# A change to a kernel

A Trainium2 kernel in raw Bass for eight cores. Each change is traced through the code before it is run; then its result is given, and at the end why.

## The inputs

From the reference program:

~~~python
D_MODEL = 1024
BATCH = 1
SEQ = 512
DEPTH = 1
HEAD_DIM = 64
H_A = 4
H_B = 4
H_C = 4
KV_C = 2
H_D = 4
N_MIXERS = 4
D_MIX = HEAD_DIM * (H_A + H_B + H_C + H_D)
N_IN = 3 * HEAD_DIM * H_A + 3 * HEAD_DIM * H_B + HEAD_DIM * (H_C + 2 * KV_C) + 3 * HEAD_DIM * H_D + H_D
DILATED_GROUPS = ((128, 1), (512, 4), (2048, 16))
BAND_BLOCK = 128
MOBA_BLOCK = 256
MOBA_TOPK = 3
MOBA_Q_CHUNK = 128
SWA_WINDOW = 128
FOX_Q_BLOCK = 128
N_BUCKETS = 32
T5_MAX_DISTANCE = 2048
N_BIAS_HEADS = H_A + H_B + H_C
D_FF = -(-(8 * D_MODEL) // (3 * 256)) * 256
EPS = 1e-6
NEG = -1e30
SCALE = HEAD_DIM ** -0.5
kernel_name = 'hybrid_parallel_heads_dilated_moba_swa_fox'
_drawn_inputs = setup_inputs
def setup_inputs(seed: int = 0) -> dict:
    key = jax.random.key(seed)
    ks = jax.random.split(key, 13)
    nrm = jax.random.normal
    return {
        'x': nrm(ks[0], (BATCH, SEQ, D_MODEL), jnp.float32),
        'norm1_g': 1.0 + 0.1 * nrm(ks[1], (DEPTH, D_MODEL), jnp.float32),
        'w_in': nrm(ks[2], (DEPTH, D_MODEL, N_IN), jnp.float32) * D_MODEL ** -0.5,
        'f_bias': 2.0 + 0.5 * nrm(ks[3], (DEPTH, H_D), jnp.float32),
        'sinks': 0.5 * nrm(ks[4], (DEPTH, H_C), jnp.float32),
        'mix_norm_g': 1.0 + 0.1 * nrm(ks[5], (DEPTH, D_MIX), jnp.float32),
        'w_out': nrm(ks[6], (DEPTH, D_MIX, D_MODEL), jnp.float32) * D_MIX ** -0.5,
        'norm2_g': 1.0 + 0.1 * nrm(ks[7], (DEPTH, D_MODEL), jnp.float32),
        'w_gate': nrm(ks[8], (DEPTH, D_MODEL, D_FF), jnp.float32) * D_MODEL ** -0.5,
        'w_up': nrm(ks[9], (DEPTH, D_MODEL, D_FF), jnp.float32) * D_MODEL ** -0.5,
        'w_down': nrm(ks[10], (DEPTH, D_FF, D_MODEL), jnp.float32) * D_FF ** -0.5,
        'rel_bias': 0.5 * nrm(ks[11], (N_BUCKETS, N_BIAS_HEADS), jnp.float32),
        'final_g': 1.0 + 0.1 * nrm(ks[12], (D_MODEL,), jnp.float32),
    }
def setup_inputs(seed=0):
    import zlib
    import numpy as np
    out = dict(_drawn_inputs(seed))
    spreads = {}
    factors = {'sinks': 8.0}
    for name, (base, spread) in spreads.items():
        noise = np.random.default_rng([zlib.crc32(name.encode()), seed]).standard_normal(out[name].shape)
        drawn = base * np.exp(spread * noise) if base else spread * noise
        out[name] = __import__('jax').numpy.asarray(drawn.astype(out[name].dtype))
    for name, factor in factors.items():
        out[name] = (out[name] * factor).astype(out[name].dtype)
    return out
~~~

## The kernel

This version passes the check below. Parts that the changes do not touch are left out, as marked.

~~~python
from contextlib import ExitStack
import numpy as np
import concourse.bass as bass
from concourse import mybir
F32 = mybir.dt.float32
F32R = mybir.dt.float32r
ALU = mybir.AluOpType
ACT = mybir.ActivationFunctionType
P = 128
CORES = 8
SEQ = 512
OWN = SEQ // CORES
D_MODEL = 1024
HEAD_DIM = 64
N_BUCKETS = 32
T5_MAX_DISTANCE = 2048
D_FF = 2816
EPS = 1e-6
NEG = -1e30
SCALE = HEAD_DIM ** -0.5
LOWEST = -3.0e38
NT = SEQ // P
NK = D_MODEL // P
FC = D_FF // P
PAIRS = 8
GROUP_D, GROUP_C, GROUP_A, GROUP_B = range(4)
# ... lines 27 to 31 left out
GROUP_COLS = 4 * HEAD_DIM
HEADS_D = 4
V_COLS = GROUP_COLS + HEADS_D
C_KEYS = 256
ROW = SEQ + OWN
BIAS_HEADS = 12
BIAS_ROW = {GROUP_A: 0, GROUP_B: 4, GROUP_C: 8}
# ... lines 39 to 45 stand in the diff
PART_ROWS = P
HALF = SEQ // 2
OVER_X, OVER_W = 2 * NT, 2 * SPLIT
# ... lines 49 to 54 left out
SUM_COLS = 32
X_SLOTS = -(-NK * SEQ // PIECE)
PROJ_BANKS = (0, 1, 6)
FIRST_BANKS = (0, 1, 6, 2, 3, 4)
SCORE, TURN, VALUE = 2, 4, 7
def group_of(pair):
    return pair // 2
def head_of(pair, side):
    c = pair % 2
    return c + 2 * side if group_of(pair) == GROUP_C else 2 * c + side
# ... lines 65 to 67 left out
def seat_of(pair, side):
    return 1 - side if pair % 2 == 1 and group_of(pair) != GROUP_C else side
# ... lines 70 to 81 left out
PIECES = pieces()
PIECE_AT = {what: p for p, what in enumerate(PIECES)}
def is_split(p):
    return PIECES[p][0] in "kv"
SPLIT_PIECES = [p for p in range(len(PIECES)) if is_split(p)]
SPLIT_AT = {p: i for i, p in enumerate(SPLIT_PIECES)}
# ... lines 88 to 93 left out
def plan():
# ... lines 95 to 102 left out
    def step(*what):
        events.append(what)
# ... lines 105 to 137 left out
    def project_k(g, a):
# ... lines 139 to 147 left out
    def project_v(g, tiles):
        for t in tiles:
            project_tile(g, t)
            step("drain_v", g, t)
            if g == GROUP_B:
                for i in range(2):
                    free(AFTER_TILES[2 * t + i], ("tile", t))
            if t == NT - 1:
                for half in range(2):
                    use("v", g, half)
    def project_q(g):
        for half in range(2):
# ... lines 160 to 166 left out
        use("q", g, 1)
    def turn_q(g):
        job("turn_q", g)
# ... lines 170 to 177 stand in the diff
        for half in halves:
            step("out", n, half)
# ... lines 180 to 191 stand in the diff
    for half in range(2):
        split(2 + half)
        for k in range(half * NK // 2, (half + 1) * NK // 2):
# ... lines 195 to 204 left out
    for a in range(2):
        step("drain_k", GROUP_D, a)
    for t in range(NT):
        step("drain_v", GROUP_D, t)
# ... lines 209 to 213 left out
    job("project_k", GROUP_C, 0)
    spend("k", GROUP_C, 0)
    step("drain_k", GROUP_C, 0)
    use("v", GROUP_D, 1)
# ... lines 218 to 227 stand in the diff
    step("drain_turned_vc")
    project_k(GROUP_A, 1)
    scores(GROUP_D)
    exp(0)
    exp(1)
    project_v(GROUP_A, (0,))
    turn(0)
# ... lines 235 to 242 stand in the diff
    turn_mix(GROUP_D)
    project_k(GROUP_B, 1)
    project_q(GROUP_C)
    project_v(GROUP_B, (0,))
# ... lines 247 to 276 left out
    turn(6)
    turn(7)
    out(0, 0)
# ... lines 280 to 296 stand in the diff
        for n in (6, 7):
            out(n, half)
        step("keep_y", half)
    step("turn_y", 0)
    step("add_y", 0)
    for c in range(CHUNKS):
        for i, part in enumerate(TURNED_TILES):
# ... lines 304 to 314 left out
                step("norm_y")
            if c >= 1 and i == 1:
# ... lines 317 to 325 stand in the diff
        use("down", f, 0)
        if f == 2:
# ... lines 328 to 334 stand in the diff
        step("square_z", half)
    step("finish")
    assert [p for p in range(len(PIECES)) if WIDTHS[p] > NK * P and slot_of[p][0] >= RAW] == []
    assert sorted(used_at) == list(range(len(PIECES)))
    return events, jobs, slot_of, used_at
def band_constants():
# ... lines 341 to 346 left out
    onehot = (np.arange(N_BUCKETS)[:, None] == bucket).astype(np.float32)
    causal = dist >= 0
    bands = (dist <= 128).astype(int) + (dist % 4 == 0) + (dist % 16 == 0)
    add = np.zeros((BIAS_HEADS + 1, ROW), np.float32)
    add[0:4] = np.where(causal & (bands > 0), np.log(np.maximum(bands, 1)), NEG)
    add[4:8] = np.where(causal, 0.0, NEG)
    add[8:12] = np.where(causal & (dist < 128), 0.0, NEG)
    add[MASK_ROW] = np.where(causal, 0.0, NEG)
    return onehot, add
# ... lines 356 to 361 stand in the diff
        "ident": np.eye(P),
        "flip": (p[:, None] // OWN == p // OWN) & (p[:, None] % OWN == OWN - 1 - p % OWN),
        "fold": p[:, None] % OWN == p % OWN,
        "ones": np.ones((P, 1)),
        "pick": np.zeros((P, 2, P)),
    }
# ... lines 368 to 374 stand in the diff
def hybrid_layer(nc, x_turned, x_own, weights, vectors, consts, rel_bias, onehot, band_add, future, final_gain, out):
    EVENTS, JOBS, SLOT_OF, USED_AT = plan()
    LANDED_AT = [sum(slot == SLOT_OF[p][0] for slot, _ in SLOT_OF[2:p + 1]) for p in range(len(PIECES))]
    JOB_ORDER = list(JOBS)
    TURN_JOBS = [what for what in JOB_ORDER if what[0].startswith("turn")]
    bias_rows = nc.dram_tensor("bias_rows", (BIAS_HEADS, ROW), F32, kind="Internal")
    with ExitStack() as ctx:
        def sb(name, shape, dt=F32):
            return ctx.enter_context(nc.sbuf_tensor(name, shape, dt))
        def sem(name):
            return ctx.enter_context(nc.semaphore(name))
        raw = sb("raw", [P, RAW, PIECE])
        keys = sb("keys", [P, 4, SEQ])
# ... lines 388 to 391 left out
        q_rows = sb("q_rows", [P, P])
        q_turned = sb("q_turned", [P, PAIRS, OWN])
        bias = sb("bias", [P, 6, SEQ])
# ... lines 395 to 404 stand in the diff
        minus_half = sb("minus_half", [P, NT])
        mean = sb("mean", [P, NT])
        rstd = sb("rstd", [P, NT])
        rstd_q = sb("rstd_q", [P, 1])
# ... lines 409 to 426 stand in the diff
        keys_flat, vals_flat = flat(keys, P, 4 * SEQ), flat(vals, P, 2 * NT * V_COLS)
        squares = [bias[:, i, :] for i in range(6)] + [vals_flat[:, NT * V_COLS + i * SEQ:NT * V_COLS + (i + 1) * SEQ]
                                                       for i in range(2)]
        sums = probs[:, 2, :]
# ... lines 431 to 438 stand in the diff
        y = keys[:, 3, :]
        bias_flat = flat(bias, P, 6 * SEQ)
        hidden = bias_flat[:, 0:FC * OWN].rearrange("p (f t) -> p f t", t=OWN)
# ... lines 442 to 453 left out
        ps = ctx.enter_context(nc.psum_tensor("ps", [P, 8, SEQ], F32))
        x_landed = [sem(f"x_landed{k}") for k in range(NK)]
        slot_landed = [sem(f"slot_landed{i}") for i in range(SLOTS)]
        first_landed = [[sem(f"first_landed{p}_{half}") for half in range(2)] for p in range(2)]
        first_hi = [sem(f"first_hi{p}") for p in range(2)]
        first_lo = [sem(f"first_lo{p}") for p in range(2)]
        split_lo = [sem(f"split_lo{i}") for i in range(SPLIT)]
        vec_landed = sem("vec_landed")
# ... lines 462 to 468 stand in the diff
        x_hi = sem("x_hi")
        x_lo = sem("x_lo")
        x_own_kept = sem("x_own_kept")
        squared = sem("squared")
# ... lines 473 to 479 stand in the diff
        rstd_kept = sem("rstd_kept")
        v_tiles_done = sem("v_tiles_done")
# ... lines 482 to 488 left out
        gate_step = sem("gate_step")
        softplus_ready = sem("softplus_ready")
        table_done = sem("table_done")
        rows_ready = sem("rows_ready")
        rows_stored = sem("rows_stored")
        bias_landed = [sem(f"bias_landed{n}") for n in range(PAIRS)]
        bias_ready = sem("bias_ready")
        scores_ready = sem("scores_ready")
# ... lines 497 to 531 left out
        z_scaled = [sem(f"z_scaled{half}") for half in range(2)]
        out_stored = sem("out_stored")
        def as_f32(ap):
            return ap.bitcast(F32)
        def constant(name, parts=P):
            return const[0:parts, CONST_AT[name]:CONST_AT[name] + CONSTS[name]]
        def vector(name, i, parts=P):
            return vec[0:parts, VECTOR_AT[name] + i:VECTOR_AT[name] + i + 1]
        def bank_of(what):
            j = JOBS[what]
            return ps[:, FIRST_BANKS[j] if j < len(FIRST_BANKS) else PROJ_BANKS[j % 3], :]
# ... lines 543 to 582 left out
        def wait_split(eng, p):
            at = SPLIT_AT[p]
            eng.wait_ge(split_lo[at % SPLIT], at // SPLIT + 1)
        x_raw = [flat(raw, P, RAW * PIECE)[:, (RAW - X_SLOTS) * PIECE + k * SEQ:(RAW - X_SLOTS) * PIECE + (k + 1) * SEQ]
# ... lines 587 to 589 left out
        def side_rows(side):
            return slice(side * OWN, (side + 1) * OWN)
# ... lines 592 to 599 left out
        def y_bank(half):
            return ps[:, SCORE + half, 0:HALF]
        def turned_y_bank(half):
# ... lines 603 to 608 stand in the diff
            if group_of(n) == GROUP_C:
                return bias[:, 5, n % 2 * C_KEYS:(n % 2 + 1) * C_KEYS]
            return bias[:, {GROUP_D: 0, GROUP_A: 1 + n % 2, GROUP_B: 3 + n % 2}[group_of(n)], :]
# ... lines 612 to 622 left out
        def store(eng, half):
            cols = half_cols(half)
            for side in range(2):
                eng.dma_start(out[:, side * SEQ + cols.start:side * SEQ + cols.stop], z[side_rows(side), cols])\
                    .then_inc(out_stored, 16)
        def first_half(half):
            return slice(half * NK * P // 2, (half + 1) * NK * P // 2)
        def low_part(eng, p):
            at = SPLIT_AT[p]
# ... lines 632 to 634 left out
        block = ctx.enter_context(nc.Block())
        @block.sync
        def _(sp):
            def weights_of(p):
                return bass.AP(tensor=weights.tensor, offset=STARTS[p], ap=[[WIDTHS[p], P], [1, WIDTHS[p]]])
            def load(p):
                slot, held = SLOT_OF[p]
                if held[0] == "x":
                    sp.wait_ge(x_lo, NK)
                    sp.wait_ge(squared, NK)
                elif held[0] == "raw" and is_split(held[1]):
                    wait_split(sp, held[1])
                elif held[0] in ("raw", "split"):
                    sp.wait_ge(pieces_used, USED_AT[held[1]])
                elif held[0] == "tile":
                    wait_job(sp, ("project_v", GROUP_B, held[1]))
                elif held[0] == "scores":
                    sp.wait_ge(top_ready, PAIRS)
                elif held[0] == "values":
                    sp.wait_ge(values_ready, PAIRS)
                sp.dma_start(raw_piece(p), weights_of(p)).then_inc(slot_landed[slot], 16)
# ... lines 656 to 711 stand in the diff
                    pool.tensor_tensor(x_own_turned[:], as_f32(h[:, NT - 1, :, 0, OWN:]), as_f32(h[:, NT - 1, :, 1, OWN:]),
                                       ALU.add).then_inc(x_own_kept, 1)
                elif e[0] == "mean_squares":
# ... lines 715 to 722 stand in the diff
                elif e[0] == "norm_mix":
                    g = e[1]
                    pool.wait_ge(g_mean_ready, g + 1)
                    pool.tensor_tensor(g_rstd[:, g:g + 1], g_mean[:, g:g + 1], minus_half[:, 0:1],
                                       ALU.pow).then_inc(g_rstd_ready, 1)
                elif e[0] == "norm_y":
                    pool.wait_ge(y_mean_ready, 1)
                    pool.tensor_tensor(y_rstd[:], y_mean[:], minus_half[:, 0:1], ALU.pow).then_inc(y_rstd_ready, 1)
                elif e[0] == "finish":
                    pool.wait_ge(z_mean_ready, 1)
# ... lines 733 to 738 stand in the diff
                    at = SPLIT_AT[p]
                    wait_landed(act, p)
                    if at >= SPLIT:
                        act.wait_ge(pieces_used, USED_AT[SPLIT_PIECES[at - SPLIT]])
                    act.activation(w_hi[:, at % SPLIT, 0:WIDTHS[p]], raw_piece(p), ACT.Copy).then_inc(split_hi[at % SPLIT], 1)
                elif e[0] == "split_first":
                    _, p, half = e
# ... lines 746 to 749 left out
                elif e[0] == "split_x":
                    k = e[1]
                    act.wait_ge(x_landed[k], 16)
                    act.wait_ge(vec_landed, 16)
                    act.activation(h[:, :, k, 0, :], by_tiles(x_raw[k]), ACT.Copy, scale=vector("norm1", k)).then_inc(x_hi, 1)
# ... lines 755 to 764 left out
                elif e[0] == "drain_v":
                    _, g, t = e
# ... lines 767 to 807 left out
                elif e[0] == "mix":
# ... lines 809 to 811 left out
                    at = slice(n * HEAD_DIM, (n + 1) * HEAD_DIM)
                    if seat_of(n, 0) == 0:
                        act.activation(mix[:, at], value_bank(n), ACT.Copy, scale=inv[:, n:n + 1]).then_inc(mixed, 1)
                    else:
                        for side in range(2):
                            act.activation(mix[side_rows(side), at], value_bank(n)[side_rows(side), :], ACT.Copy,
                                           scale=inv[side_rows(1 - side), n:n + 1]).then_inc(mixed, 1)
# ... lines 819 to 836 stand in the diff
                    wait_job(act, what)
                    for a in range(2):
                        n = 2 * g + a
                        act.activation(mix_turned[:, n, :], bank_of(what)[:, a * OWN:(a + 1) * OWN], ACT.Copy,
                                       scale=vector("mix", n)).then_inc(mix_gained, 1)
# ... lines 842 to 846 left out
                elif e[0] == "square_y":
                    act.wait_ge(y_kept, 2)
                    for half in range(2):
                        act.activation(unread_z[half], y[:, half_cols(half)], ACT.Square,
                                       accum_out=y_squares[:, half:half + 1]).then_inc(y_squared, 1)
# ... lines 852 to 858 left out
                elif e[0] == "square_z":
                    half = e[1]
                    act.wait_ge(*z_done(half))
                    act.activation(unread_z[half], y_bank(half), ACT.Square,
                                   accum_out=z_squares[:, half:half + 1]).then_inc(z_squared, 1)
                elif e[0] == "finish":
# ... lines 865 to 867 left out
                    act.activation(z[:, cols], z_gained[:, cols], ACT.Copy, scale=z_rstd[:]).then_inc(z_scaled[0], 1)
                    act.wait_ge(z_scaled[0], 1)
                    store(act, 0)
# ... lines 871 to 876 stand in the diff
                elif e[0] == "split_first":
                    _, p, half = e
                    cols = first_half(half)
                    dve.wait_ge(first_hi[p] if half == 0 else split_hi[p], 1)
                    dve.tensor_tensor(w_lo[:, p, cols], raw_piece(p)[:, cols], as_f32(w_hi[:, p, cols]), ALU.subtract)\
                        .then_inc(first_lo[p] if half == 0 else split_lo[p], 1)
                elif e[0] == "split_x":
                    k = e[1]
# ... lines 885 to 890 stand in the diff
                elif e[0] == "drain_k":
                    _, g, a = e
                    what = ("project_k", g, a)
                    wait_job(dve, what)
                    dve.wait_ge(rstd_kept, 1)
# ... lines 896 to 902 stand in the diff
                        ins = dve.tensor_tensor(keys[:, 2 * (full(g) % 2) + a, :], bank_of(what), rstd_row[:], ALU.mult)
                    ins.then_inc(keys_ready, 1)
# ... lines 905 to 909 left out
                elif e[0] == "drain_turned_q":
# ... lines 911 to 913 left out
                    dve.tensor_copy(q_turned[:, 2 * g:2 * g + 2, :],
                                    bank_of(what)[:, 0:2 * OWN].rearrange("p (a c) -> p a c", c=OWN)).then_inc(queries_ready, 1)
                elif e[0] == "gates":
                    dve.wait_ge(gates_turned, 1)
# ... lines 918 to 931 stand in the diff
                        dve.tensor_tensor(rows[:, at:at + width], ps[0:BIAS_HEADS, table_bank(part), 0:width],
                                          rows[:, at:at + width], ALU.add).then_inc(rows_ready, 1)
                elif e[0] == "max":
                    n = e[1]
                    w = width_of(n)
                    dve.wait_ge(scores_ready, n + 1)
# ... lines 938 to 944 left out
                    dve.tensor_scalar(shift[:, n:n + 1], top[:, n:n + 1], -1.0, None, ALU.mult).then_inc(shift_ready, 1)
# ... lines 946 to 978 left out
                elif e[0] == "norm_y":
                    dve.wait_ge(y_folded, 1)
                    dve.tensor_scalar(y_mean[:], ps[:, VALUE, 0:1], 1.0 / D_MODEL, EPS, ALU.mult, ALU.add).then_inc(y_mean_ready, 1)
                elif e[0] == "drain_gu":
# ... lines 983 to 988 left out
                    dve.tensor_scalar(gu_rows[c % 2][:, 0:width], bank_of(what)[:, 0:width], y_rstd[:], None,
                                      ALU.mult).then_inc(gu_rows_ready, 1)
                elif e[0] == "gate":
                    c = e[1]
                    blocks, f = gu_width(c) // P, c * GU // P
                    dve.wait_ge(silu_ready, c + 1)
                    dve.tensor_tensor(hidden[:, f:f + blocks, :], gate_bank(c)[:, :, 1, :], silu[:, 0:blocks, :],
# ... lines 996 to 1002 stand in the diff
                    cols = half_cols(1)
                    dve.wait_ge(z_folded, 1)
                    dve.tensor_scalar(z_mean[:], ps[:, VALUE, 1:2], 1.0 / D_MODEL, EPS, ALU.mult, ALU.add).then_inc(z_mean_ready, 1)
                    dve.wait_ge(z_rstd_ready, 1)
                    dve.scalar_tensor_tensor(z[:, cols], y_bank(1), z_rstd[:], gain_rows[:, cols], ALU.mult,
                                             ALU.mult).then_inc(z_scaled[1], 1)
        @block.tensor
        def _(pe):
            ident, ones, flip, fold = (constant(name) for name in ("ident", "ones", "flip", "fold"))
# ... lines 1012 to 1017 stand in the diff
                pe.matmul(bank, a[0], b[0], start=first, stop=False)
                pe.matmul(bank, a[0], b[1], start=False, stop=False)
                return pe.matmul(bank, a[1], b[0], start=False, stop=last)
            def own_rows(bank, rows, low, high, start, stop):
                pe.matmul(bank[side_rows(0), :], rows, low, start=start, stop=stop)
                return pe.matmul(bank[side_rows(1), :], rows, high, start=start, stop=stop)
# ... lines 1024 to 1043 stand in the diff
                    pe.wait_ge(squared, NK)
                    pe.wait_ge(rows_ready, 2)
                    for k in range(NK):
                        part = slice(k % 4 * SUM_COLS, (k % 4 + 1) * SUM_COLS)
                        mm = pe.matmul(ps[part, TURN + 1, :], ones.broadcast_to([P, SUM_COLS]), squares[k], start=k < 4,
                                       stop=k >= 4)
                    mm.then_inc(squares_added, 1)
                elif e[0] == "mean_squares":
                    pe.wait_ge(sums_kept, 1)
                    for t in range(NT):
                        mm = pe.matmul(ps[:, VALUE, t:t + 1], sums[:, t * P:(t + 1) * P], ones, start=True, stop=True)
                    mm.then_inc(sums_turned, 1)
                elif e[0] == "spread_rstd":
                    pe.wait_ge(rstd_ready, 1)
                    for t in range(NT):
                        pe.transpose(ps[:, VALUE, t * P:(t + 1) * P], rstd[:, t:t + 1].broadcast_to([P, P]), ident)
# ... lines 1060 to 1067 stand in the diff
                    first = NT - C_KEYS // P if g == GROUP_C else 0
                    wait_bank(pe, e)
                    wait_split(pe, p)
                    for k in range(NK):
                        mm = thrice(bank_of(e)[:, 0:SEQ - first * P], weight(p, k * P, P), rows_of(k, first, NT), k == 0,
                                    k == NK - 1)
                    mm.then_inc(pieces_used, 1)
                elif e[0] == "project_v":
# ... lines 1076 to 1081 stand in the diff
                            wait_split(pe, p)
                        tile, w = rows_of(k, t), weight(p, k % 4 * cols, cols)
                        mm = thrice(bank_of(e)[:, 0:cols], tile, w, k == 0, k == NK - 1)
                        if t == NT - 1 and k % 4 == 3:
                            mm.then_inc(pieces_used, 1)
                    if t < NT - 1:
                        mm.then_inc(v_tiles_done, 1)
                elif e[0] == "project_q":
                    _, g, half = e
# ... lines 1091 to 1095 left out
                    for k in range(4 * half, 4 * half + 4):
                        low, high = (raw_piece(p)[:, k % 4 * GROUP_COLS + a * P:k % 4 * GROUP_COLS + (a + 1) * P] for a in range(2))
                        mm = own_rows(bank_of(what)[:, 0:P], x_own_turned[:, k, :], low, high, k == 0, k == NK - 1)
                    mm.then_inc(pieces_used, 1)
                elif e[0] == "turn_q":
# ... lines 1101 to 1103 left out
                    pe.matmul(bank_of(e)[:, 0:P], q_rows[:], flip, start=True, stop=True).then_inc(turns_done, 1)
                elif e[0] == "turn_vc":
                    wait_bank(pe, e)
                    pe.wait_ge(vc_ready, 1)
                    for t in range(C_KEYS // P):
                        mm = pe.transpose(bank_of(e)[:, t * P:(t + 1) * P], vals_c_turned[:, t * P:(t + 1) * P], ident)
                    mm.then_inc(turns_done, 1)
                elif e[0] == "gates":
                    pe.wait_ge(values_kept, NT)
                    for t in range(NT):
                        mm = pe.matmul(ps[0:HEADS_D, TURN, t * P:(t + 1) * P], vals[:, 0, t, GROUP_COLS:V_COLS], ident,
                                       start=True, stop=True)
# ... lines 1116 to 1121 stand in the diff
                elif e[0] == "scores":
                    g = e[1]
                    pe.wait_ge(queries_ready, g + 1)
# ... lines 1125 to 1131 stand in the diff
                        bank = ps[:, SCORE + n % 2, 0:width_of(n)]
                        k = keys_c if g == GROUP_C else keys[:, 2 * (full(g) % 2) + n % 2, :]
                        for side in range(2):
                            mm = pe.matmul(bank[side_rows(seat_of(n, side)), :], q_turned[side_rows(side), n, :],
                                           k[side_rows(side), :], start=True, stop=g != GROUP_D)
                        if g != GROUP_D:
# ... lines 1138 to 1144 stand in the diff
                    pe.wait_ge(exp_ready, n + 1)
                    if n >= 2:
                        pe.wait_ge(turned_kept, n - 1)
                    for t in range(width_of(n) // P):
                        ks = slice(t * P, (t + 1) * P)
                        mm = pe.transpose(ps[:, TURN + n % 2, ks], probs[:, n % 3, ks], ident)
                    mm.then_inc(turned, 1)
                elif e[0] == "values":
                    n = e[1]
                    g, tiles = group_of(n), width_of(n) // P
                    pe.wait_ge(turned_kept, n + 1)
                    pe.wait_ge(values_kept, values_count(g, 0 if g == GROUP_C else NT - 1))
                    if n >= 1:
                        pe.wait_ge(mixed, mixed_count(n - 1))
                    for t in range(tiles):
                        v = vals_c[:, t, :] if g == GROUP_C else vals[:, full(g) % 2, t, n % 2 * P:(n % 2 + 1) * P]
                        for side in range(2):
                            at = t * P + seat_of(n, side) * OWN
                            mm = pe.matmul(value_bank(n)[side_rows(side), :], probs_turned[:, n % 2, at:at + OWN],
# ... lines 1164 to 1170 left out
                elif e[0] == "turn_mix":
# ... lines 1172 to 1174 left out
                    for a in range(2):
                        for side in range(2):
                            half, n = side_rows(side), 2 * g + a
                            mm = pe.matmul(bank_of(e)[half, a * OWN:(a + 1) * OWN], mix[half, n * HEAD_DIM:(n + 1) * HEAD_DIM],
# ... lines 1179 to 1184 left out
                elif e[0] == "out":
                    _, n, half = e
# ... lines 1187 to 1192 left out
                    mm = own_rows(y_bank(half), mix_turned[:, n, :], w[:, cols], w[:, SEQ + cols.start:SEQ + cols.stop], n == 0,
# ... lines 1194 to 1257 left out
    for kind, at, part in PIECES:
# ... lines 1259 to 1286 left out
    x, norm1_g, w_in, f_bias, sinks, mix_norm_g, w_out, norm2_g, w_gate, w_up, w_down, rel_bias, final_g = arrays
    onehot, band_add = band_constants()
# ... lines 1289 to 1305 left out
        first = (c + 1) * OWN - SEQ
        turned = np.roll(x[0], -first, axis=0).T.reshape(NK, P, SEQ)
        future = np.where(np.arange(SEQ) + first < 0, NEG, 0.0).astype(np.float32)
# ... lines 1309 to 1317 left out
~~~

## The check

Each version is built for the chip and then run in the instruction-level simulator with its race detector on. The run must end, and the outputs must be finite and agree with the reference within bounds. A version can fail by a data race, a semaphore race, a deadlock, NaN or inf, wrong values, a read of memory that it has not written, or a refusal by the build. The simulator fills memory that was never written with NaN and refuses most reads of bytes that still belong to an earlier tile.

## Change 1, to the kernel above

~~~diff
--- before.py
+++ after.py
@@ -39,7 +39,7 @@
 MASK_ROW = BIAS_HEADS
 WARM_UP = 4
 PIECE = 4 * V_COLS
-RAW = 20
+RAW = 21
 SPLIT = 4
 GU = SEQ
 CHUNKS = -(-D_FF // GU)
@@ -170,8 +170,8 @@
         step("drain_turned_q", g)
     def norm_mix(g):
         job("norm_mix", g)
+        step("scale_mix", g)
     def turn_mix(g):
-        step("scale_mix", g)
         job("turn_mix", g)
         step("drain_mix", g)
     def out(n, *halves):
@@ -180,12 +180,13 @@
             if half == 1:
                 spend("out", n, 0)
                 use("out", n, 0)
-    for p, half, tiles in ((0, 0, (0,)), (1, 0, (1, 2)), (0, 1, (3,)), (1, 1, (4, 5, 6, 7))):
+    for p, half, tiles in ((0, 0, (0, 1, 2, 3)), (0, 1, (4, 5, 6, 7)), (1, 0, ()), (1, 1, ())):
         step("split_first", p, half)
         for k in tiles:
             step("split_x", k)
     for p in range(2):
         free(slot_of[p][0], ("raw", p))
+    step("keep_gain")
     for a in range(2):
         job("project_k", GROUP_D, a)
         spend("k", GROUP_D, a)
@@ -218,10 +219,10 @@
     job("project_vc")
     spend("v", GROUP_C, 0)
     step("drain_vc")
-    step("decay")
     use("k", GROUP_C, 0)
     use("v", GROUP_C, 0)
     turn_q(GROUP_D)
+    step("decay")
     step("mask_bias")
     project_k(GROUP_A, 0)
     job("turn_vc")
@@ -235,8 +236,8 @@
     turn(1)
     project_v(GROUP_A, (1,))
     values(0)
+    project_v(GROUP_A, (2,))
     values(1)
-    project_v(GROUP_A, (2,))
     project_v(GROUP_A, (3,))
     norm_mix(GROUP_D)
     project_k(GROUP_B, 0)
@@ -280,17 +281,16 @@
     norm_mix(GROUP_A)
     out(1, 0)
     values(6)
+    out(0, 1)
+    out(1, 1)
     values(7)
     for s in AFTER_VALUES:
         free(s, ("values",))
-    out(0, 1)
+    out(2, 0, 1)
     turn_mix(GROUP_A)
-    out(1, 1)
     norm_mix(GROUP_B)
-    out(2, 0, 1)
-    out(3, 0)
+    out(3, 0, 1)
     turn_mix(GROUP_B)
-    out(3, 1)
     out(4, 0, 1)
     out(5, 0, 1)
     for half in range(2):
@@ -317,9 +317,7 @@
                 step("turn_gu", c - 1)
                 step("gate", c - 1)
         step("drain_gu", c)
-        if c == 2:
-            step("load_gain")
-    for f in range(FC - 4):
+    for f in range(FC - 2):
         for half in range(2):
             step("down", f, half)
         spend("down", f, 0)
@@ -328,7 +326,7 @@
             step("turn_gu", CHUNKS - 1)
             step("gate", CHUNKS - 1)
     for half in range(2):
-        for f in range(FC - 4, FC):
+        for f in range(FC - 2, FC):
             step("down", f, half)
             if half == 1:
                 spend("down", f, 0)
@@ -356,6 +354,9 @@
 CONSTS = {"ident": P, "flip": P, "fold": P, "ones": 1, "pick": 2 * P}
 CONST_AT = dict(zip(CONSTS, np.cumsum([0] + list(CONSTS.values())).tolist()))
 CONST_COLS = sum(CONSTS.values())
+FULL_COLS = CONST_AT["pick"]
+REST_AT = 32
+PICK_ROWS = REST_AT + HEADS_D
 def matrix_constants():
     p = np.arange(P)
     parts = {
@@ -368,7 +369,8 @@
     for pair in range(2):
         for side in range(2):
             seat = seat_of(pair, side)
-            parts["pick"][head_of(pair, side), pair, seat * OWN:(seat + 1) * OWN] = 1.0
+            for at in (0, REST_AT):
+                parts["pick"][at + head_of(pair, side), pair, seat * OWN:(seat + 1) * OWN] = 1.0
     return np.concatenate([np.asarray(parts[name], np.float32).reshape(P, -1) for name in CONSTS], axis=1)
 VECTORS = {"norm1": NK, "norm2": NK, "mix": PAIRS, "sink": 2, "f_bias": 1}
 VECTOR_AT = dict(zip(VECTORS, np.cumsum([0] + list(VECTORS.values())).tolist()))
@@ -395,10 +397,27 @@
         probs = sb("probs", [P, 3, SEQ])
         probs_turned = sb("probs_turned", [P, 2, SEQ])
         mix = sb("mix", [P, PAIRS * HEAD_DIM])
+        with ExitStack() as first:
+            decay = first.enter_context(nc.sbuf_tensor("decay", [PICK_ROWS, SEQ], F32R))
+            pick = first.enter_context(nc.sbuf_tensor("pick", [PICK_ROWS, 2 * P], F32R))
         mix_turned = sb("mix_turned", [P, PAIRS, OWN])
+        unread_rows = sb("unread", [P, P + OWN])
+        unread = unread_rows[:, 0:P]
+        g_squares = sb("g_squares", [P, 4])
+        g_mean = sb("g_mean", [P, 4])
+        g_rstd = sb("g_rstd", [P, 4])
+        y_squares = sb("y_squares", [P, 2])
+        y_mean = sb("y_mean", [P, 1])
+        y_rstd = sb("y_rstd", [P, 1])
+        z_squares = sb("z_squares", [P, 2])
+        z_mean = sb("z_mean", [P, 1])
+        z_rstd = sb("z_rstd", [P, 1])
+        sink_e = sb("sink_e", [P, PAIRS])
+        total_c = sb("total_c", [P, PAIRS])
+        inv = sb("inv", [P, PAIRS])
         h2 = sb("h2", [P, NK, OWN])
-        unread = sb("unread", [P, P])
         rstd_row = sb("rstd_row", [P, SEQ])
+        gain_rows = sb("gain_rows", [P, SEQ])
         const = sb("const", [P, CONST_COLS])
         vec = sb("vec", [P, sum(VECTORS.values())])
         table = sb("table", [N_BUCKETS, BIAS_HEADS])
@@ -409,18 +428,6 @@
         top = sb("top", [P, PAIRS])
         shift = sb("shift", [P, PAIRS])
         total = sb("total", [P, PAIRS])
-        sink_e = sb("sink_e", [P, PAIRS])
-        total_c = sb("total_c", [P, PAIRS])
-        inv = sb("inv", [P, PAIRS])
-        g_squares = sb("g_squares", [P, 4])
-        g_mean = sb("g_mean", [P, 4])
-        g_rstd = sb("g_rstd", [P, 4])
-        y_squares = sb("y_squares", [P, 2])
-        y_mean = sb("y_mean", [P, 1])
-        y_rstd = sb("y_rstd", [P, 1])
-        z_squares = sb("z_squares", [P, 2])
-        z_mean = sb("z_mean", [P, 1])
-        z_rstd = sb("z_rstd", [P, 1])
         def flat(t, parts, width):
             names = "abcd"[:len(t.shape) - 1]
             return t[0:parts].rearrange(f"p {' '.join(names)} -> p ({' '.join(names)})")[:, 0:width]
@@ -431,8 +438,8 @@
         valid = keys[:, 3, :]
         hot = flat(probs, N_BUCKETS, ROW)
         rows = flat(probs_turned, BIAS_HEADS, ROW)
-        decay = mix[0:HEADS_D, 0:SEQ]
-        gain_rows = keys[:, 0, :]
+        zeros = mix[0:HEADS_D, 0:SEQ]
+        gain_row, future_row, ones_row = flat(keys, 1, D_MODEL), keys[0:1, 2, :], keys[0:1, 3, 0:P]
         z = keys[:, 1, :]
         x_rows = keys[:, 2, :]
         z_gained = x_rows
@@ -462,7 +469,6 @@
         const_landed = sem("const_landed")
         table_landed = sem("table_landed")
         x_rows_landed = sem("x_rows_landed")
-        gain_landed = sem("gain_landed")
         zeros_ready = sem("zeros_ready")
         split_hi = [sem(f"split_hi{i}") for i in range(SPLIT)]
         pieces_used = sem("pieces_used")
@@ -473,7 +479,12 @@
         squares_added = sem("squares_added")
         sums_kept = sem("sums_kept")
         sums_turned = sem("sums_turned")
-        future_landed = sem("future_landed")
+        row_landed = sem("row_landed")
+        rows_spread = sem("rows_spread")
+        future_kept = sem("future_kept")
+        gain_kept = sem("gain_kept")
+        pick_landed = sem("pick_landed")
+        pick_ready = sem("pick_ready")
         mean_ready = sem("mean_ready")
         rstd_ready = sem("rstd_ready")
         rstd_spread = sem("rstd_spread")
@@ -603,6 +614,8 @@
             return ps[:, TURN + half, 0:HALF]
         def y_done(half):
             return (out_done, 1) if half == 0 else (pieces_used, USED_AT[PIECE_AT["out", PAIRS - 1, 0]])
+        def spread_bank(row):
+            return ps[:, TURN + 1 if row == 0 else PROJ_BANKS[2], :]
         def z_done(half):
             return (down_done, 1) if half == 0 else (pieces_used, len(PIECES))
         def bias_of(n):
@@ -656,56 +669,49 @@
             def load_first(p, half):
                 cols = first_half(half)
                 sp.dma_start(raw_piece(p)[:, cols], weights_of(p)[:, cols]).then_inc(first_landed[p][half], 16)
+            def load_x(k):
+                sp.dma_start(x_raw[k], x_turned[k]).then_inc(x_landed[k], 16)
+            load_first(0, 0)
+            sp.dma_start(vec[:], vectors).then_inc(vec_landed, 16)
+            for k in range(NK // 2):
+                load_x(k)
+            load_first(0, 1)
+            for k in range(NK // 2, NK):
+                load_x(k)
+            load_first(1, 0)
+            load_first(1, 1)
+            load(2)
+            sp.dma_start(hot, onehot).then_inc(table_landed, 16)
+            sp.dma_start(table[:], rel_bias).then_inc(table_landed, 16)
+            sp.dma_start(rows, band_add[0:BIAS_HEADS, :]).then_inc(table_landed, 16)
+            load(3)
+            sp.dma_start(const[:, 0:FULL_COLS], consts[:, 0:FULL_COLS]).then_inc(const_landed, 16)
+            sp.dma_start(const[0:PICK_ROWS, FULL_COLS:], consts[0:PICK_ROWS, FULL_COLS:]).then_inc(pick_landed, 16)
+            for p in range(4, 8):
+                load(p)
+            sp.wait_ge(rows_ready, 2)
+            sp.dma_start(bias_rows.ap(), rows).then_inc(rows_stored, 16)
+            for p in (8, 9, 10):
+                load(p)
+            for p in range(11, len(PIECES)):
+                load(p)
+            sp.wait_ge(z_scaled[1], 1)
+            store(sp, 1)
+            sp.wait_ge(out_stored, 64)
+        @block.gpsimd
+        def _(pool):
             def load_bias(n, side):
                 g, w = group_of(n), width_of(n)
                 if g == GROUP_D:
                     src = bass.AP(tensor=band_add.tensor, offset=MASK_ROW * ROW, ap=[[1, OWN], [1, w]])
                 else:
                     src = bass.AP(tensor=bias_rows, offset=(BIAS_ROW[g] + head_of(n, side)) * ROW + SEQ - w, ap=[[1, OWN], [1, w]])
-                sp.dma_start(bias_of(n)[side_rows(seat_of(n, side)), :], src).then_inc(bias_landed[n], 16)
-            def load_x(k):
-                sp.dma_start(x_raw[k], x_turned[k]).then_inc(x_landed[k], 16)
-            load_first(0, 0)
-            sp.dma_start(vec[:], vectors).then_inc(vec_landed, 16)
-            load_x(0)
-            load_first(1, 0)
-            load_x(1)
-            load_x(2)
-            load_first(0, 1)
-            load_x(3)
-            load_first(1, 1)
-            for k in range(4, NK):
-                load_x(k)
-            load(2)
-            sp.dma_start(hot, onehot).then_inc(table_landed, 16)
-            sp.dma_start(table[:], rel_bias).then_inc(table_landed, 16)
-            sp.dma_start(rows, band_add[0:BIAS_HEADS, :]).then_inc(table_landed, 16)
-            load(3)
-            sp.dma_start(const[:], consts).then_inc(const_landed, 16)
-            sp.dma_start(valid, bass.AP(tensor=future.tensor, offset=0, ap=[[0, P], [1, SEQ]])).then_inc(future_landed, 16)
-            for p in range(4, 8):
-                load(p)
-            sp.wait_ge(rows_ready, 2)
-            sp.dma_start(bias_rows.ap(), rows).then_inc(rows_stored, 16)
-            for p in (8, 9, 10):
-                load(p)
-            sp.wait_ge(squares_added, 1)
-            sp.wait_ge(rows_stored, 16)
-            ahead = iter(range(11, len(PIECES)))
-            for n in range(1, PAIRS):
-                for side in range(2):
-                    load_bias(n, side)
-                load(next(ahead))
-            for p in ahead:
-                load(p)
-            sp.wait_ge(z_scaled[1], 1)
-            store(sp, 1)
-            sp.wait_ge(out_stored, 64)
-        @block.gpsimd
-        def _(pool):
+                pool.dma_start(bias_of(n)[side_rows(seat_of(n, side)), :], src).then_inc(bias_landed[n], 16)
             pool.memset(q_turned[:], 0.0).then_inc(zeros_ready, 1)
             pool.memset(minus_half[:], -0.5).then_inc(zeros_ready, 1)
-            pool.memset(decay, 0.0).then_inc(zeros_ready, 1)
+            pool.memset(ones_row, 1.0).then_inc(zeros_ready, 1)
+            pool.memset(zeros, 0.0).then_inc(zeros_ready, 1)
+            pool.memset(as_f32(decay[:]), 0.0).then_inc(zeros_ready, 1)
             for e in EVENTS:
                 if e[0] == "sum_squares":
                     pool.wait_ge(x_lo, NK)
@@ -715,8 +721,14 @@
                     pool.wait_ge(mean_ready, 1)
                     pool.wait_ge(zeros_ready, 2)
                     pool.tensor_tensor(rstd[:], mean[:], minus_half[:], ALU.pow).then_inc(rstd_ready, 1)
+                elif e[0] == "spread_rstd":
+                    pool.wait_ge(squares_added, 1)
+                    pool.wait_ge(rows_stored, 16)
+                    for n in range(1, PAIRS):
+                        for side in range(2):
+                            load_bias(n, side)
                 elif e[0] == "mask_bias":
-                    pool.wait_ge(future_landed, 16)
+                    pool.wait_ge(future_kept, 1)
                     for n in range(1, PAIRS):
                         pool.wait_ge(bias_landed[n], 32)
                         pool.tensor_tensor(bias_of(n), bias_of(n), valid[:, SEQ - width_of(n):], ALU.add).then_inc(bias_ready, 1)
@@ -733,6 +745,8 @@
                     pool.tensor_tensor(z_rstd[:], z_mean[:], minus_half[:, 0:1], ALU.pow).then_inc(z_rstd_ready, 1)
         @block.scalar
         def _(act):
+            act.dma_start(future_row, bass.AP(tensor=future.tensor, offset=0, ap=[[SEQ, 1], [1, SEQ]])).then_inc(row_landed, 16)
+            act.dma_start(gain_row, bass.AP(tensor=final_gain.tensor, offset=0, ap=[[D_MODEL, 1], [1, D_MODEL]])).then_inc(row_landed, 16)
             for e in EVENTS:
                 if e[0] == "split":
                     p = e[1]
@@ -819,18 +833,12 @@
                 elif e[0] == "square_mix":
                     g = e[1]
                     act.wait_ge(mixed, mixed_count(2 * g + 1))
-                    act.activation(unread[:], mix[:, g * P:(g + 1) * P], ACT.Square,
+                    act.activation(unread, mix[:, g * P:(g + 1) * P], ACT.Square,
                                    accum_out=g_squares[:, g:g + 1]).then_inc(g_squared, 1)
                 elif e[0] == "load_x_rows":
                     act.wait_ge(scores_ready, 5)
                     for side in range(2):
                         act.dma_start(x_rows[side_rows(side), :], x_own[:, side * SEQ:(side + 1) * SEQ]).then_inc(x_rows_landed, 16)
-                elif e[0] == "load_gain":
-                    act.wait_ge(scores_ready, PAIRS)
-                    for side in range(2):
-                        act.dma_start(gain_rows[side_rows(side), :],
-                                      bass.AP(tensor=final_gain.tensor, offset=side * SEQ, ap=[[0, OWN], [1, SEQ]]))\
-                            .then_inc(gain_landed, 16)
                 elif e[0] == "drain_mix":
                     g = e[1]
                     what = ("turn_mix", g)
@@ -871,6 +879,8 @@
         @block.vector
         def _(dve):
             z_gate, soft, log_f, c_sum = (probs[0:4, k, :] for k in (0, 1, 2, 0))
+            dve.wait_ge(rows_spread, 1)
+            dve.tensor_copy(valid, spread_bank(0)).then_inc(future_kept, 1)
             for e in EVENTS:
                 if e[0] == "split":
                     low_part(dve, e[1])
@@ -885,6 +895,9 @@
                     dve.wait_ge(x_hi, k + 1)
                     dve.scalar_tensor_tensor(h[:, :, k, 1, :], by_tiles(x_raw[k]), vector("norm1", k), as_f32(h[:, :, k, 0, :]), ALU.mult,
                                              ALU.subtract).then_inc(x_lo, 1)
+                elif e[0] == "keep_gain":
+                    dve.wait_ge(rows_spread, 2)
+                    dve.tensor_copy(gain_rows[:], spread_bank(1)).then_inc(gain_kept, 1)
                 elif e[0] == "mean_squares":
                     dve.wait_ge(sums_turned, 1)
                     dve.tensor_scalar(mean[:], ps[:, VALUE, 0:NT], 1.0 / (SUM_COLS * D_MODEL), EPS, ALU.mult, ALU.add).then_inc(mean_ready, 1)
@@ -896,7 +909,7 @@
                     if g == GROUP_C:
                         ins = dve.tensor_tensor(keys_c[:], bank_of(what)[:, 0:C_KEYS], rstd_row[:, SEQ - C_KEYS:], ALU.mult)
                     else:
-                        if g == GROUP_A:
+                        if g == GROUP_A and a == 1:
                             dve.wait_ge(bias_ready, 7)
                         elif g == GROUP_B:
                             dve.wait_ge(scores_ready, 2)
@@ -918,14 +931,19 @@
                     dve.tensor_scalar(z_gate, ps[0:4, TURN, :], vector("f_bias", 0, 4), None, ALU.add).then_inc(gate_step, 1)
                     dve.wait_ge(gate_step, 1)
                     dve.scalar_tensor_tensor(soft, z_gate, -1.0, z_gate, ALU.mult, ALU.max).then_inc(gate_step, 1)
+                    dve.wait_ge(pick_landed, 16)
+                    dve.tensor_copy(pick[:], constant("pick", PICK_ROWS)).then_inc(pick_ready, 1)
                 elif e[0] == "decay":
                     dve.wait_ge(softplus_ready, 2)
                     dve.scalar_tensor_tensor(log_f, z_gate, 0.0, soft, ALU.min, ALU.subtract).then_inc(gate_step, 1)
-                    dve.wait_ge(zeros_ready, 3)
+                    dve.wait_ge(zeros_ready, 5)
                     dve.wait_ge(gate_step, 3)
-                    dve.tensor_tensor_scan(c_sum, log_f, decay, 0.0, ALU.add, ALU.add).then_inc(gate_step, 1)
+                    dve.tensor_tensor_scan(c_sum, log_f, zeros, 0.0, ALU.add, ALU.add).then_inc(gate_step, 1)
                     dve.wait_ge(gate_step, 4)
-                    dve.tensor_scalar(decay, c_sum, -1.0, None, ALU.mult).then_inc(gate_step, 1)
+                    high, rest = decay[0:HEADS_D, :], decay[REST_AT:PICK_ROWS, :]
+                    dve.tensor_scalar(high, c_sum, -1.0, None, ALU.mult).then_inc(gate_step, 1)
+                    dve.wait_ge(gate_step, 5)
+                    dve.scalar_tensor_tensor(rest, c_sum, -1.0, as_f32(high), ALU.mult, ALU.subtract).then_inc(gate_step, 1)
                 elif e[0] == "table":
                     for part, (at, width) in enumerate(((0, SEQ), (SEQ, ROW - SEQ))):
                         dve.wait_ge(table_done, part + 1)
@@ -996,7 +1014,6 @@
                                       ALU.mult).then_inc(hidden_ready, 1)
                 elif e[0] == "square_z" and e[1] == 0:
                     cols = half_cols(0)
-                    dve.wait_ge(gain_landed, 32)
                     dve.wait_ge(z_squared, 1)
                     dve.tensor_tensor(z_gained[:, cols], y_bank(0), gain_rows[:, cols], ALU.mult).then_inc(z_gain_ready, 1)
                 elif e[0] == "finish":
@@ -1012,6 +1029,13 @@
             pe.wait_ge(zeros_ready, 1)
             for _ in range(WARM_UP):
                 pe.matmul(ps[:, VALUE, :], q_turned[:, 0:2, :], q_turned[:], start=True, stop=True)
+            pe.wait_ge(zeros_ready, 3)
+            pe.wait_ge(row_landed, 32)
+            pe.matmul(spread_bank(0), ones_row, future_row, start=True, stop=True).then_inc(rows_spread, 1)
+            for side in range(2):
+                mm = pe.matmul(spread_bank(1)[side_rows(side), :], ones_row[:, 0:OWN], gain_row[:, side * SEQ:(side + 1) * SEQ],
+                               start=True, stop=True)
+            mm.then_inc(rows_spread, 1)
             def weight(p, at, width):
                 return tuple(w[:, SPLIT_AT[p] % SPLIT, at:at + width] for w in (w_hi, w_lo))
             def thrice(bank, a, b, first, last):
@@ -1024,20 +1048,20 @@
             def rows_of(k, t, end=None):
                 tiles = t if end is None else slice(t, end)
                 return h[:, tiles, k, 0, :], h[:, tiles, k, 1, :]
-            def first_keys():
+            def first_keys(a):
+                p, bank = PIECE_AT["k", GROUP_D, a], bank_of(("project_k", GROUP_D, a))
                 for k in range(NK):
-                    for a in range(2):
-                        p = PIECE_AT["k", GROUP_D, a]
-                        if k == 0:
-                            pe.wait_ge(first_lo[p], 1)
-                        elif k == NK // 2:
-                            wait_split(pe, p)
-                        if a == 0:
-                            pe.wait_ge(x_lo, k + 1)
-                        mm = thrice(bank_of(("project_k", GROUP_D, a)), weight(p, k * P, P), rows_of(k, 0, NT), k == 0,
-                                    k == NK - 1)
-                        if k == NK - 1:
-                            mm.then_inc(pieces_used, 1)
+                    (hi, lo), (x_high, x_low) = weight(p, k * P, P), rows_of(k, 0, NT)
+                    if k == 0:
+                        pe.wait_ge(first_lo[p], 1)
+                    elif k == NK // 2:
+                        wait_split(pe, p)
+                    pe.wait_ge(x_hi, k + 1)
+                    pe.matmul(bank, hi, x_high, start=k == 0, stop=False)
+                    pe.matmul(bank, lo, x_high, start=False, stop=False)
+                    pe.wait_ge(x_lo, k + 1)
+                    mm = pe.matmul(bank, hi, x_low, start=False, stop=k == NK - 1)
+                mm.then_inc(pieces_used, 1)
             for e in EVENTS:
                 if e[0] == "sum_squares":
                     pe.wait_ge(const_landed, 16)
@@ -1060,8 +1084,7 @@
                     pe.matmul(ps[:, TURN + 1, 0:1], fold[OWN:, :], rstd[OWN:, NT - 1:NT], start=True,
                               stop=True).then_inc(rstd_spread, 1)
                 elif e[:2] == ("project_k", GROUP_D):
-                    if e[2] == 0:
-                        first_keys()
+                    first_keys(e[2])
                 elif e[0] in ("project_k", "project_vc"):
                     kind, g, a = ("k", *e[1:]) if e[0] == "project_k" else ("v", GROUP_C, 0)
                     p = PIECE_AT[kind, g, a]
@@ -1076,6 +1099,8 @@
                     _, g, t = e
                     cols = V_COLS if g == GROUP_D else GROUP_COLS
                     wait_bank(pe, e)
+                    if (g, t) == (GROUP_D, 0):
+                        pe.wait_ge(gain_kept, 1)
                     for k in range(NK):
                         p = PIECE_AT["v", g, k // 4]
                         if t == 0 and k % 4 == 0:
@@ -1116,6 +1141,7 @@
                     mm.then_inc(gates_turned, 1)
                 elif e[0] == "table":
                     pe.wait_ge(table_landed, 48)
+                    pe.wait_ge(future_kept, 1)
                     for part, (at, width) in enumerate(((0, SEQ), (SEQ, ROW - SEQ))):
                         pe.matmul(ps[0:BIAS_HEADS, table_bank(part), 0:width], table[:], hot[:, at:at + width], start=True,
                                   stop=True).then_inc(table_done, 1)
@@ -1125,7 +1151,8 @@
                     pe.wait_ge(keys_ready, keys_count(g, 0 if g == GROUP_C else 1))
                     if g == GROUP_D:
                         pe.wait_ge(values_kept, NT)
-                        pe.wait_ge(gate_step, 5)
+                        pe.wait_ge(gate_step, 6)
+                        pe.wait_ge(pick_ready, 1)
                     else:
                         pe.wait_ge(top_ready, 2 * g)
                     for n in (2 * g, 2 * g + 1):
@@ -1138,7 +1165,7 @@
                             mm.then_inc(scores_ready, 1)
                     if g == GROUP_D:
                         for n in (0, 1):
-                            pe.matmul(ps[:, SCORE + n, :], constant("pick", HEADS_D)[:, n * P:(n + 1) * P], decay[:], start=False,
+                            pe.matmul(ps[:, SCORE + n, :], pick[:, n * P:(n + 1) * P], decay[:], start=False,
                                       stop=True).then_inc(scores_ready, 1)
                 elif e[0] == "turn":
                     n = e[1]
~~~

### Trace

1. The diff, in order:
- `RAW` 20 to 21: one more slot in `raw`, one more `slot_landed` index.
- `scale_mix` moves from `turn_mix` into `norm_mix`.
- The first splits are reordered: piece 0 with all eight x tiles, then piece 1. A `keep_gain` step is added.
- `decay` moves behind `turn_q(GROUP_D)`; the `values`, `out` and `down` steps are reordered; `load_gain` goes.
- Constants: `FULL_COLS`, `REST_AT = 32`, `PICK_ROWS = 36`; `pick` gets a second copy of its rows at 32.
- SBUF: `decay` and `pick` in a nested stack closed before `mix_turned`; the statistics move up; `unread` widens; `gain_rows` is its own tensor.
- Views of `keys`: `gain_row` (slots 0 and 1), `future_row` (slot 2), `ones_row` (slot 3), all on partition 0. `zeros` takes the old `decay` view of `mix`.
- Semaphores `row_landed`, `rows_spread`, `future_kept`, `gain_kept`, `pick_landed`, `pick_ready` replace `gain_landed` and `future_landed`.
- `spread_bank`: banks 3 and 6.
- DMA: SP loads reordered, bias loads moved to GpSimd, row loads on ScalarE.
- Vector: the `valid` and `gain_rows` copies, a changed wait in `drain_k`, `decay` in two parts.
- PE: spreading matmuls, `first_keys` per `a`, new waits, F32R decay matmuls.

2. `RAW`: slots come from `plan()`, mostly left out; the printed lines use `RAW` and `SLOTS` alone, and growth is one `PIECE` of 4·260·4 = 4160 bytes per partition. A total cannot be formed, since many tensors are left out. The nested stack gives back 3072 bytes.

3. First splits and `first_keys`. For `a` = 0 the PE waits `first_lo[0]`, then `x_hi` at k+1 and `x_lo` at k+1. k = 0 waits 1 and 1; k = 4 also waits for the split of the second half; k = 7 waits 8 and 8. Both engines split x tiles in the order 0 to 7, and the k-th increment belongs to tile k. For `a` = 1 the x waits already hold, and `first_lo[1]` and, from k = 4, the split of the second half guard the weights. The `pieces_used` increments keep the order 0, 1. This closes.

4. The nested stack. `decay` takes 512·4 = 2048 bytes and `pick` 1024. If the released range is reused in order, `mix_turned` (8·64·4 = 2048) lies on `decay`; `unread` (768) and the first of the statistics lie on `pick`. Can a later tensor be written while the PE still reads `pick`? The printed `max` waits `scores_ready` at n+1, and `scores_ready` reaches 2 only after the last pick matmul. `mix_turned` and `g_squares` are written after `mixed`, far behind. No printed line breaks the order.

5. `decay` and `pick` values. Pool clears all 36 rows through `as_f32`; the Vector engine waits `zeros_ready` 5, then writes rows 0 to 3 and 32 to 35, with `gate_step` at 5 between the halves and 6 for the PE. Rows 4 to 31 stay 0. The `pick` copy reads `const[0:36]`, filled by a DMA whose `pick_landed` 16 is waited. Start partitions 0 and 32 are legal for these rows. The second part takes `c_sum` at partition 0 and `high` at partition 0, one quadrant. This closes as written.

6. Who makes the row views? ScalarE issues two DMAs, each adding 16 to `row_landed`; the PE waits 32, the full total. `ones_row` is the third Pool memset, and the PE waits `zeros_ready` 3. `future_row` is `keys[0:1, 2, :]`, `gain_row` covers slots 0 and 1, so the inputs do not overlap one another. All bytes are written before the PE reads them.

7. The spreading on the PE, in order:
`pe.matmul(spread_bank(0), ones_row, future_row, ...).then_inc(rows_spread, 1)`, then two matmuls into `spread_bank(1)` whose stationary operand is `ones_row[:, 0:OWN]`, the last adding the second `rows_spread`.
Meanwhile the Vector engine begins with `dve.wait_ge(rows_spread, 1)` and `dve.tensor_copy(valid, spread_bank(0))`.
Question: does that copy touch anything that the later two matmuls read? `valid = keys[:, 3, :]` stands unchanged as a context line; it covers partition 0, slot 3, columns 0 to 511. `ones_row` is `keys[0:1, 3, 0:P]`: the same partition, slot 3, columns 0 to 127. The copy therefore overwrites the 64 ones that both later matmuls load as weights.

8. Does anything hold the copy back? `rows_spread` becomes 1 when the first matmul completes. The second and third matmuls are behind it on the PE and their completion raises the count to 2. The copy waits for 1 only. No other wait stands before it on the Vector queue; it is that engine's first instruction. On the PE side nothing after the first matmul waits for `future_kept` until the `table` step. The overview page of the Trainium skill says the engines run in parallel and synchronise only through semaphores. Could PE order help? It orders the PE's own matmuls, and says nothing of a Vector write. So the reads of `ones_row[:, 0:64]` and the write of `valid[0, 0:64]` are unordered in both directions, on every schedule. A late reader would use future-mask values in place of 1.0 for the gain.

9. The remaining places. Bank 3 is read by that copy and reused by `table`, if `table_bank` names it; the PE now waits `future_kept` there. Bank 6 is the third job's bank by `FIRST_BANKS`; the wait on `gain_kept` at `(GROUP_D, 0)` precedes its matmuls. `gain_row` in slots 0 and 1 is overwritten by `drain_k` of group D, which follows the `rows_spread` 2 wait of `keep_gain` on the same engine.

10. `drain_k` of group A drops `bias_ready` for `a` = 0. If `full(GROUP_A)` is 1, that writes slot 2, where `future_row` was read before `rows_spread` 1, while `a` = 1 writes slot 3 and still waits 7, so the mask readers are done. The bias loads on GpSimd wait `squares_added` and `rows_stored`, as SP did; `mask_bias` follows in Pool's own order with waits of 32 per pair.

11. Removing `load_gain` removes its `gain_landed` wait of 32. The reordered `out` and `down` loops depend on left-out waits and are not settled here.

12. Weighing. The build-side doubts (space, memset through `as_f32`) rest on unseen matters. The overlap of `valid` with `ones_row` is certain from printed lines, comes at the very start, and no semaphore orders it. The race detector is forecast to report the Vector write of `keys` slot 3 against the PE reads of `ones_row`.

Verdict before the run: it fails with a data race (chance of passing: 5 in 100).

### Result

The version failed with a data race.

~~~text
RaceCondition: Single-core race (core 0)
WRITE(keys) without proper synchronization with prior op READ(keys) which is PE instruction #7, but this WRITE is only synchronized with PE instructions through #5.
Prior Instruction I-838 :  PE Matmult out=[dt.float32@ps_set+265216:[[4096, 64], [1, 512]]] in=[dt.float32@keys_set+512:[[2048, 1], [1, 512]], dt.float32@keys_set+1536:[[2048, 1], [1, 64]]] start_tensor_calc=True stop_tensor_calc=True tile_size=(32, 64) tile_position=(0, 64)  update:S[rows_spread]++1
Current Instruction I-588 : DVE TensorCopy wait:S[rows_spread]>=1 out=[dt.float32@keys_set+1536:[[2048, 128], [1, 512]]] in=[dt.float32@ps_set+2560:[[4096, 128], [1, 512]]]  update:S[future_kept]++1
~~~

## Trying a fix

Steps 7 and 8 found this fault. PE #7 is the `side` 1 gain matmul, reading `ones_row` at offset 1536; I-588 is the `valid` copy. `rows_spread` 1 covers PE through #5, the future matmul, so the copy has to wait for 2.

~~~diff
--- before.py
+++ after.py
@@ -880,5 +880,5 @@
         def _(dve):
             z_gate, soft, log_f, c_sum = (probs[0:4, k, :] for k in (0, 1, 2, 0))
-            dve.wait_ge(rows_spread, 1)
+            dve.wait_ge(rows_spread, 2)
             dve.tensor_copy(valid, spread_bank(0)).then_inc(future_kept, 1)
             for e in EVENTS:
~~~

The second `rows_spread` increment is attached to the last gain matmul, and matmuls complete in order, so a count of 2 covers every reader of `ones_row`. Those matmuls wait only for `zeros_ready` 3 and `row_landed` 32, neither of which needs the Vector engine, so no deadlock arises. The patch takes no space. What remains is a hidden fault in the reused `decay` and `pick` bytes, the SBUF total, or the reordered `out` and `down` steps. Chance of passing: 85 in 100.

The patched version passed the check.

The run confirms that the copy now follows the last reader of `ones_row`; the patched version was not run on a chip. The wait for 2 cures the fault and keeps the whole change. It gives up the overlap of the `valid` copy with the two gain matmuls. Keeping `ones_row` in bytes that the copy does not write is another place to mend. The remaining risks in the forecast rest on left-out lines, and the pass proves no single hunk.

## Why change 1 failed

The rule is in the code and the message: a write must be ordered after every earlier read of its bytes, not only after the instruction that makes its input. Before the change no ones lay in that slot: `valid` was filled by a DMA, and its printed readers on Pool waited for `future_landed` 16.

On a chip the hazard is real: the Trainium skill's overview ("Trainium Architecture — The Big Picture") calls unsynchronised access to one memory by independent engines a real hazard. A copy that came first would put future-mask values, 0 or `NEG`, in place of the 1.0 weights of the gain matmuls. No run here shows how often that would happen.

The trace in hindsight. The forecast was right, and steps 7 and 8 decided it.

False are the bank numbers. Step 1 says "banks 3 and 6" and step 9 "Bank 3 is read by that copy"; `TURN + 1` is 4 + 1 = 5, and `ps_set+2560` is 5·512. Bank 6 is right.

Step 2 leaves out two printed growths: `gain_rows` as its own tensor takes 2048 bytes per partition, and `unread` grows by 256. The 3072 bytes of the nested stack are no saving against the version before, which had no such tensors.

Step 9's `table_bank` and third-job bank, step 10's `full(GROUP_A)` and step 11's loops rest on left-out lines. The patched version keeps the same code there, so the check reported no fault in them, which settles nothing about the chip.

To carry over. When a scratch operand is placed inside a buffer that a later copy fills, count every instruction that reads it, and check that the copy's wait covers the last reader, not only the one that produces its input.
